# A change to a kernel

A Trainium2 kernel in raw Bass. Each change is traced through the code before it is run; then its result is given, and at the end why.

## The inputs

From the reference program:

~~~python
D_MODEL = 1024
BATCH = 1
SEQ = 1024
DEPTH = 1
D_MIX = D_MODEL
RET_HEADS = 8
RET_HEAD_DIM = 64
RET_WIDTH = RET_HEADS * RET_HEAD_DIM
RET_CHUNK = 128
ROPE_BASE = 10000.0
DSA_HEADS = 8
DSA_HEAD_DIM = 64
DSA_WIDTH = DSA_HEADS * DSA_HEAD_DIM
DSA_LATENT = 128
IDX_HEADS = 8
IDX_DIM = 64
IDX_TOPK_MAX = 256
Q_BLOCK = 128
PLE_DIM = 256
D_FF = -(-8 * D_MODEL // (3 * 256)) * 256
EPS = 1e-6
IN_COLS = 4 * RET_WIDTH + DSA_WIDTH + DSA_LATENT + IDX_HEADS * IDX_DIM + IDX_DIM + IDX_HEADS
kernel_name = "hymba_style_retention_dsa_hybrid"
_drawn_inputs = setup_inputs
def setup_inputs(seed: int = 0) -> dict:
    key = jax.random.key(seed)
    ks = jax.random.split(key, 24)
    f32 = jnp.float32
    def nrm(k, shape, fan_in):
        return jax.random.normal(k, shape, f32) * (fan_in ** -0.5)
    def gain(k, shape):
        return 1.0 + 0.02 * jax.random.normal(k, shape, f32)
    def bias(k, shape):
        return 0.02 * jax.random.normal(k, shape, f32)
    L = DEPTH
    x = jax.random.normal(ks[0], (BATCH, SEQ, D_MODEL), f32)
    p = jax.random.normal(ks[1], (DEPTH, BATCH, SEQ, PLE_DIM), f32)
    offsets = jax.random.randint(ks[2], (BATCH, 1), 0, 1024, dtype=jnp.int32)
    positions = offsets + jnp.arange(SEQ, dtype=jnp.int32)[None, :]
    return {
        "x": x,
        "p": p,
        "positions": positions,
        "pre_mix_g": gain(ks[3], (L, D_MODEL)),
        "w_in": nrm(ks[4], (L, D_MODEL, IN_COLS), D_MODEL),
        "ret_norm_g": gain(ks[5], (L, RET_HEADS, RET_HEAD_DIM)),
        "ret_norm_b": bias(ks[6], (L, RET_HEADS, RET_HEAD_DIM)),
        "kv_norm_g": gain(ks[7], (L, DSA_LATENT)),
        "idx_k_norm_g": gain(ks[8], (L, IDX_DIM)),
        "idx_k_norm_b": bias(ks[9], (L, IDX_DIM)),
        "w_uk": nrm(ks[10], (L, DSA_HEADS, DSA_HEAD_DIM, DSA_LATENT), DSA_HEAD_DIM),
        "w_uv": nrm(ks[11], (L, DSA_HEADS, DSA_LATENT, DSA_HEAD_DIM), DSA_LATENT),
        "w_out": nrm(ks[12], (L, D_MIX, D_MODEL), D_MIX),
        "post_mix_g": gain(ks[13], (L, D_MODEL)),
        "pre_ffn_g": gain(ks[14], (L, D_MODEL)),
        "w_ffn_gate": nrm(ks[15], (L, D_MODEL, D_FF), D_MODEL),
        "w_ffn_up": nrm(ks[16], (L, D_MODEL, D_FF), D_MODEL),
        "w_ffn_down": nrm(ks[17], (L, D_FF, D_MODEL), D_FF),
        "post_ffn_g": gain(ks[18], (L, D_MODEL)),
        "w_ple_up": nrm(ks[19], (L, PLE_DIM, D_MODEL), PLE_DIM),
        "w_ple_gate": nrm(ks[20], (L, D_MODEL, D_MODEL), D_MODEL),
        "ple_norm_g": gain(ks[21], (L, D_MODEL)),
    }
def setup_inputs(seed=0):
    import zlib
    import numpy as np
    out = dict(_drawn_inputs(seed))
    spreads = {}
    factors = {'ret_norm_g': 20.082,
     'ret_norm_b': 19.814,
     'kv_norm_g': 5.943,
     'idx_k_norm_g': 3.347,
     'idx_k_norm_b': 3.91,
     'post_mix_g': 3.679,
     'pre_ffn_g': 3.819,
     'post_ffn_g': 19.524,
     'ple_norm_g': 23.85}
    for name, (base, spread) in spreads.items():
        noise = np.random.default_rng([zlib.crc32(name.encode()), seed]).standard_normal(out[name].shape)
        drawn = base * np.exp(spread * noise) if base else spread * noise
        out[name] = __import__('jax').numpy.asarray(drawn.astype(out[name].dtype))
    for name, factor in factors.items():
        out[name] = (out[name] * factor).astype(out[name].dtype)
    return out
~~~

## The kernel

This version passes the check below. Parts that the changes do not touch are left out, as marked.

~~~python
from contextlib import ExitStack
import numpy as np
import concourse.bass as bass
from concourse import mybir
F32 = mybir.dt.float32
F32R = mybir.dt.float32r
I32 = mybir.dt.int32
ALU = mybir.AluOpType
ACT = mybir.ActivationFunctionType
AX = mybir.AxisListType
P = 128
S = 1024
D = 1024
RT = S // P
# ... lines 15 to 17 left out
NP = H // 2
# ... lines 19 to 42 left out
    return np.tile(inv_freq, (P, 1)), np.eye(P, dtype=np.float32), scales
# ... lines 44 to 48 left out
def build(nc, x, p, positions, pre_mix_g, w_in, ret_norm_g, ret_norm_b, kv_norm_g, idx_k_norm_g,
# ... lines 50 to 55 left out
    def sb(name, shape, at, dt=F32):
# ... lines 57 to 59 left out
    TAB = sb("tab", [P, P], 0)
    ID = TAB[:, :]
# ... lines 62 to 75 left out
    at = 0
# ... lines 77 to 110 left out
    ST = [sb(f"st{i}", [P, 256], 36 + i) for i in range(3)]
# ... lines 112 to 115 left out
    Y = sb("y", [P, RT, P], 12)
    RG = sb("rg", [P, 512], 16)
    RB = sb("rb", [P, 512], 18)
    YRT = [sb(f"yrt{i}", [P, S], a) for i, a in enumerate((168, 192.5, 196.5, 200.5))]
# ... lines 120 to 124 left out
    YRH = [sb(f"yrh{i}", [P, S], a, F32R) for i, a in enumerate((32, 68, 116, 120))]
# ... lines 126 to 165 left out
    HBP = [sb(f"hbp{i}", [P, 2, 512], a) for i, a in enumerate((136, 108))]
    HBX = sb("hbx", [P, 4, S], 12)
    HB = [[HBX[:, 2 * j:2 * j + 2, 512:S] for j in range(2)],
# ... lines 169 to 173 left out
    RWB = [sb(f"rb{i}", [P, 512], a[1]) for i, a in enumerate(RING)]
    AL = [sb(f"al{i}", [P, 512], a[0], F32R) for i, a in enumerate(RING)]
    BL = [sb(f"bl{i}", [P, 512], a[1], F32R) for i, a in enumerate(RING)]
    AH = [sb(f"ah{i}", [P, 512], a[2], F32R) for i, a in enumerate(RING)]
    BH = [sb(f"bh{i}", [P, 512], a[3], F32R) for i, a in enumerate(RING)]
    FO = sb("fo", [P, 2, RT, 512], 12)
    FO0 = sb("fo0", [P, RT, 512], 28)
    FO1 = sb("fo1", [P, RT, 512], 12)
    WG = sb("wg", [P, KT, 2, D], 76, F32R)
    WGR = sb("wgr", [P, KT, 2, D], 76)
    WUR = sb("wur", [P, 2, D], 156)
    WUH = sb("wuh", [P, 2, D], 148, F32R)
    WUL = sb("wul", [P, 2, D], 156, F32R)
    PTR = sb("ptr", [P, 2, S], 180)
    PTH = sb("pth", [P, 2, S], 44, F32R)
    PTL = sb("ptl", [P, 2, S], 52, F32R)
    XS = [[sb(f"xs{i}{j}", [P, 512], a) for j, a in enumerate(b)] for i, b in enumerate(((164, 166), (10, 74)))]
    X2H = [sb(f"x2h{i}", [P, KT, P], a, F32R) for i, a in enumerate((180, 196))]
    X2L = [sb(f"x2l{i}", [P, KT, P], a, F32R) for i, a in enumerate((184, 200))]
    GPF2 = sb("gpf2", [P, D], 140)
    GPL = sb("gpl", [P, D], 144)
    UU = [sb("uu0", [P, D], 172), sb("uu1", [P, D], 176)]
    SGG = sb("sgg", [P, D], 2)
    JK2 = sb("jk2", [P, 512], 204)
    JF = sb("jf", [P, D], 6)
    SMF = sb("smf", [P, 64], 206.25)
    PS = ctx.enter_context(nc.psum_tensor("ps", [P, 8 * 512], F32))
    def bank(i, n=512):
        return PS[:, 512 * i:512 * i + n]
    names = """a_sq v_var p_rs v_xn t_xt a_xh v_xl v_ang a_trig a_whi v_qlo a_kh v_kl p_wlo t_unit a_ev
        v_link p_link v_nrm p_nrs t_nt a_nt t_ix a_rl v_acc p_caus v_mask p_tri p_rot
        t_rb a_rb t_sc a_st p_st t_ro a_o a_silu p_zero v_lnv p_lnr v_y t_yr a_yrt
        t_lg v_lm a_ex t_tp a_tp t_pv a_ots t_ms a_ms v_ms a_mss p_mr x1_made a_fss p_fr fn_made
        a_fth v_ftl v_ts v_tl v_ws v_hs v_wt move_wt a_gh v_gl t_gu a_sg v_ht a_dhh v_dhl t_dn a_fo v_fo
        a_wgh v_wgl a_pth v_ptl a_sqs v_wv p_wr v_x2 t_x2 a_x2h v_x2l t_gt t_em a_sig v_u v_uv p_ur
        v_out load_tab load_pos load_const load_gin load_gain load_wuk load_wo
        load_retg load_pn t_kb a_qhi p_gm st_x1 t_m0 a_m0 mix_sum load_mx p_yl v_yl v_wol""".split()
    s = {n: sem(n) for n in names}
    load_x = [sem(f"load_x{i}") for i in range(RT)]
    load_raw = [sem(f"load_raw{i}") for i in range(4)]
    load_w0 = [sem(f"load_w0{i}") for i in range(2)]
    st_ret = [sem(f"st_ret{i}") for i in range(2)]
    st_m0 = [sem(f"st_m0{i}") for i in range(2)]
    st_out = [sem(f"st_out{i}") for i in range(2)]
    load_rp = [[sem(f"load_rp{i}{h}") for h in "ab"] for i in range(2)]
    load_xr = [sem(f"load_xr{i}") for i in range(2)]
    load_wr = [sem(f"load_wr{i}") for i in range(2)]
    load_dr = [sem(f"load_dr{i}") for i in range(6)]
    st_h = [sem(f"st_h{i}") for i in range(2)]
    load_wg = [sem(f"load_wg{i}") for i in range(2)]
    load_xs = [sem(f"load_xs{i}") for i in range(2)]
    NCH = 7
    block = ctx.enter_context(nc.Block())
    def pair(j, n=1024):
        return PS[:, 1024 * j:1024 * j + n]
    def raw_slot(n):
        return n if n < KT else n % 4
    def raw_count(n):
        return 16 * ((n - KT) // 4 + 1)
    def width(c):
        return SMALL if c == 0 else 512
    def unit_width(g):
        return 512 - B0 * P if KT <= g < KT + 4 else width(g // KT)
    IX0, ITEMS, PER = 2 * KT, (RT - B0) * H, 3
    def items(g):
        return range(max(0, (g - IX0) * PER), min(ITEMS, (g - IX0 + 1) * PER)) if g >= IX0 else range(0)
    EARLY, BETWEEN, AHEAD_ROUNDS, MIX_ROUNDS = 28, (2, 0, 0, 2), 7, 14
    BESIDE = {0: 2, 1: 4, 2: 5, 3: 6, 4: 8, 5: 9, 6: 9}
    beside = [(RT - 3, n) for n in range(EARLY + sum(BETWEEN), ROUNDS)]
    beside += [(b, n) for b in (RT - 2, RT - 1) for n in range(ROUNDS)]
    assert sum(BESIDE.values()) == len(beside) - AHEAD_ROUNDS - MIX_ROUNDS
    assert all(AHEAD_ROUNDS + MIX_ROUNDS + sum(BESIDE[i] for i in range(b)) >= sum(c[0] <= b for c in beside) for b in range(RT - 3, RT))
    def rounds_beside(t):
        b, h = divmod(t, H)
        m = BESIDE.get(b, 0)
        return (h + 1) * m // H - h * m // H
    HALF = (slice(0, HD), slice(HD, P))
    def query_cols(g):
        return slice(0, 512 - B0 * P) if g < KT + 4 else slice(512 - B0 * P, S - B0 * P)
    KEYS_AT = KT + 5
    LAST = NCH * KT
    YR_LAG = 3
    RAHEAD = 3
    RO_LAG = 2
    WO_HI_AT = (11, 14, 17, 20)
    YR_LO_AT = (24, 26, 28, 29)
    STEPS = RT * H
    ADD_LAG, SQ_LAG, FN_LAG, FT_LAG = 9, 10, 11, 12
    LATE = {RT - 1: 0, RT - 2: 2}
    TAIL = FT_LAG + 1
    def at_block(t, lag):
        b, h = divmod(t - lag, H)
        return b if h == H - 1 and 0 <= b < RT else None
    def ret_pair_due(n):
        hp, r = divmod(n - YR_LAG, RT)
        return hp - 2 if r == 0 and 2 <= hp < NP else None
    def at_late(t, lag):
        return next((b for b in range(RT) if t == b * H + H - 1 + lag + LATE.get(b, 5)), None)
    def at_half(t, lag):
        g, h = divmod(t - lag, 4)
# ... lines 274 to 280 stand in the diff
        if at_block(t, 7) is not None:
            tp_use.append(("mx", at_block(t, 7)))
        if 2 <= t <= STEPS + 1:
            tp_use.append(("tr", t - 2))
        if at_late(t, FT_LAG) is not None:
            tp_use.append(("ft", at_late(t, FT_LAG)))
        if at_block(t, 6) is not None:
            ms_use.append(("yt", at_block(t, 6)))
        if at_half(t, 4) is not None:
            ms_use.append(("y", at_half(t, 4)))
    tp_at = {u: n for n, u in enumerate(tp_use)}
    ms_at = {u: n for n, u in enumerate(ms_use)}
    def ms_read(n):
        v = sum(u[0] == "y" for u in ms_use[:n])
        return n - v, v
    ROWS_IN_TURN = (4, 5, 6, 7, 0, 1, 2, 3)
    squares = ([("fo0", r) for r in range(4)] + [("fo1", r) for r in range(4, RT)] + [("fo0", r) for r in range(4, RT)] +
               [("fo1", r) for r in range(4)] + [("u", i) for i in range(RT)])
    sq_at = {u: n + 1 for n, u in enumerate(squares)}
    PROLOGUE = ((0, 0), (1, 0), (0, 1), (1, 1))
    G0 = 2
    PRODUCTS = (1, 6, 5, 7, 2, 4, 3)
    def gu_at(g, m):
        return len(PROLOGUE) + len(PRODUCTS) * (g - G0) + PRODUCTS.index(m) + 1
    def split_at(g, part):
        return G0 + 3 * (g - G0) + part + 1
    def sums_at(g, i):
        return 4 * (g - G0) + i
    act_use = [("silu", *u) for u in PROLOGUE]
    dve_use = [("hidden", *u) for u in PROLOGUE]
    for g in range(G0, FT + 1):
        if g > G0:
            act_use.append(("sg2", g - 1))
            dve_use += [("c12", g - 1), ("h2", g - 1)]
# ... lines 315 to 356 left out
    def _(sp):
# ... lines 358 to 360 left out
        def proj_weights(n):
# ... lines 362 to 371 left out
            else:
                src = w[:, 0:4 * 512].rearrange("p (g c) -> p g c", g=4)[:, :, (c - 2) * P:(c - 1) * P]
                sp.dma_start(dst[:, :].rearrange("p (g c) -> p g c", g=4), src).then_inc(sm, 16)
# ... lines 375 to 408 left out
        for hp in range(NP):
            for i in range(2):
                sp.wait_ge(st_ret[i], 16 * 4 * (hp + 1))
            if hp == 1:
                sp.wait_ge(s["t_unit"], LAST)
                for dst, g in ((RG, ret_norm_g), (RB, ret_norm_b)):
                    sp.dma_start(dst[:, :], g[0:1].rearrange("a h d -> a (h d)").to_broadcast([P, 512]))\
                      .then_inc(s["load_retg"], 16)
# ... lines 417 to 435 left out
        for b in range(RT):
            sp.wait_ge(s["a_m0"], b + 1)
# ... lines 438 to 445 left out
        def load_mix(b):
            sp.dma_start(MXS[:, :], mix_dram[b * P:(b + 1) * P, :]).then_inc(s["load_mx"], 16)
        load_mix(0)
        def gate_up(g):
            for j, w in enumerate((w_ffn_gate, w_ffn_up)):
                src = w[0].rearrange("(k p) f -> p k f", p=P)[:, :, tile_of(g) * P:(tile_of(g) + 1) * P]
                sp.dma_start(RAWS[g % 2][:, j, :, :], src).then_inc(load_wr[g % 2], 16)
        for b in range(RT):
# ... lines 454 to 461 left out
            if b + 1 < RT:
                sp.wait_ge(s["a_mss"], b + 1)
                sp.wait_ge(s["p_gm"], b + 1)
                load_mix(b + 1)
            sp.wait_ge(s["x1_made"], b + 1)
            sp.dma_start(x1_dram[b * P:(b + 1) * P, :], XR[b % 2][:, :]).then_inc(s["st_x1"], 16)
            if b + 2 < RT:
                sp.wait_ge(s["st_x1"], 16 * (b + 1))
# ... lines 470 to 487 left out
        def down(n):
# ... lines 489 to 503 left out
            src = h_dram[phi + i][:, half, :] if kind == "h" else hs_dram[phi, i][:, half, :]
            sp.dma_start(RWA[n % DRING][:, :], src).then_inc(load_dr[n % DRING], 16)
            kind, i, dh = DOWN_COLS[m]
            if kind == "w":
                src = w_ffn_down[0, (phi + i) * P:(phi + i + 1) * P, dh * 512:(dh + 1) * 512]
            else:
                src = wt_dram[phi, i]
            sp.dma_start(RWB[n % DRING][:, :], src).then_inc(load_dr[n % DRING], 16)
# ... lines 512 to 526 left out
        for n in range(DRING, DSTEPS):
# ... lines 528 to 530 left out
            if n == 9:
                sp.wait_ge(st_h[1], sums_stored(FH - 2))
                sp.dma_start(PTR[:, :, :], p[0, 0].rearrange("(k q) c -> q k c", q=P)).then_inc(s["load_pn"], 16)
# ... lines 534 to 552 left out
    def _(pe):
# ... lines 554 to 557 left out
        def keep_clock(i, n):
            for _ in range(n):
                pe.transpose(bank(i, P), ID, ID)
        pe.wait_ge(s["load_tab"], 16)
        keep_clock(1, 16)
        def row_transposes(r):
# ... lines 564 to 566 left out
            for k in range(KT):
                m = pe.transpose(pair(1 + r % 2)[:, k * P:(k + 1) * P], XN[r][:, k * P:(k + 1) * P], ID)
# ... lines 569 to 571 left out
        def key_transposes():
            pe.wait_ge(s["v_nrm"], 2)
            pe.wait_ge(s["v_xl"], RT)
            for r in range(RT):
                m = pe.transpose(pair(1)[:, r * P:(r + 1) * P], KN[:, r, :], ID)
            m.then_inc(s["t_nt"], 1)
        def indexer_scores(n):
# ... lines 579 to 584 left out
            for k0 in range(0, keys, 512):
                k1 = min(k0 + 512, keys)
                for key in (KH, KL):
                    m = pe.matmul(pair(1 + n % 2)[:, k0:k1], QS[:, h, (b - B0) * P:(b - B0 + 1) * P], key[:, k0:k1],
                                  start=(key is KH), stop=(key is KL))
            m.then_inc(s["t_ix"], 1)
        def unit(g):
# ... lines 592 to 596 left out
            pe.wait_ge(s["v_xl"], min(g + 1, RT))
            o = bank(g % 2, unit_width(g))
            hi, lo = WBH[c % 2], WBL[c % 2]
            todo = list(items(g))
            for k in range(KT):
                if todo and k in (1, 4, 7):
                    indexer_scores(todo.pop(0))
                if u == 0:
                    pe.wait_ge(s["p_wlo"], c * KT + k + 1)
                if c in (1, 6):
                    m, half = u % 4, u // 4
                    cs, rs = slice(m * P, (m + 1) * P), slice(half * 512 + 512 - unit_width(g), (half + 1) * 512)
                    last = mm3(o, hi[:, k, cs], lo[:, k, cs], XTH[:, k, rs], XTL[:, k, rs], k == 0, k == KT - 1)
                else:
                    rs = slice(u * P, (u + 1) * P)
                    last = mm3(o, XTH[:, k, rs], XTL[:, k, rs], hi[:, k, 0:width(c)], lo[:, k, 0:width(c)],
                               k == 0, k == KT - 1)
            last.then_inc(s["t_unit"], 1)
        for r in range(RT + 2):
            if r < RT:
                row_transposes(r)
            if r >= 2:
                unit(r - 2)
        for g in range(KT, LAST):
            unit(g)
            if g == KEYS_AT:
                key_transposes()
        def pair_bank(n):
            hp, r = divmod(n, RT)
            if r % (RT // 2) == 0:
                pe.wait_ge(load_rp[hp % 2][2 * r // RT], 16 * (hp // 2 + 1))
            if n == 0:
                keep_clock(6, 6)
# ... lines 630 to 637 stand in the diff
            if r < RT - 1:
                if 1 <= n <= RAHEAD:
                    keep_clock(6, 4)
                if n >= 1:
                    pe.wait_ge(s["a_rb"], n)
                v01 = rp[:, r, RV:RV + 384].rearrange("p (h c) -> p h c", h=2)[:, :, 0:HD]
                m = pe.matmul(bank(7, P), rp[:, r, P:2 * P], v01, start=(r == 0), stop=True, skip_group_check=(r > 0))
            m.then_inc(s["t_rb"], 1)
        def scores(n):
            hp, r = divmod(n, RT)
            pe.wait_ge(s["a_rb"], n + 1)
            if n >= 2:
                pe.wait_ge(s["a_st"], n - 1)
# ... lines 651 to 657 stand in the diff
            hp, r = divmod(n, RT)
            pe.wait_ge(s["p_st"], n + 1)
            if n == 0:
                pe.wait_ge(s["p_zero"], 4)
            if n >= 1:
                pe.wait_ge(s["a_o"], n)
            o = bank(6, P)
            pe.matmul(o, QKT[hp % 2][:, r, 0:P], RST[hp % 2][:, r, :], start=True, stop=False)
            for h in range(2):
                m = pe.matmul(o, ST[n % 3][:, h * P:(h + 1) * P], RP[hp % 2][:, r, RV + h * P:RV + (h + 1) * P],
                              start=False, stop=(h == 1))
# ... lines 669 to 677 stand in the diff
        for n in range(NP * RT + RO_LAG):
            if n + RAHEAD < NP * RT:
                pair_bank(n + RAHEAD)
            if n < NP * RT:
                scores(n)
            if n >= RO_LAG:
                ret_out(n - RO_LAG)
            if ret_pair_due(n) is not None:
                ret_transpose(ret_pair_due(n))
        def tp_free(use):
            if tp_at[use] >= 1:
                pe.wait_ge(s["a_tp"], tp_at[use])
        def ms_free(use):
            a, v = ms_read(ms_at[use])
            if a:
                pe.wait_ge(s["a_ms"], a)
            if v:
                pe.wait_ge(s["v_ms"], v)
        def head_keys(h):
            if h == 0:
                pe.wait_ge(s["load_wuk"], 16 * 2)
                pe.wait_ge(s["a_nt"], 1)
            if h < 4:
                pe.wait_ge(s["a_m0"], RT // 2 + h + 1)
            else:
                pe.wait_ge(s["v_kl"], 1 + 1 + (0, 2, 1, 4)[h - 4])
            for k0 in range(0, S, 512):
                m = pe.matmul(pair(KEYS_PAIR[h])[:, k0:k0 + 512], WUK[:, h, :, :].rearrange("p j d -> p (j d)"),
                              CKVT[:, k0:k0 + 512], start=True, stop=True)
            m.then_inc(s["t_kb"], 1)
        def logits(t):
            b, h = divmod(t, H)
            if h == 0:
                pe.wait_ge(s["v_qlo"], KT + b + 1)
# ... lines 712 to 718 left out
            for k0 in range(0, keys, 512):
                k1 = min(k0 + 512, keys)
                o = pair(t % 2)[:, k0:k1]
# ... lines 722 to 724 left out
        def prob_transposes(t):
# ... lines 726 to 728 left out
            for j in range(b + 1):
                m = pe.transpose(pair(2)[:, j * P:(j + 1) * P], LM[t % 3][:, j * P:(j + 1) * P], ID)
            m.then_inc(s["t_tp"], 1)
        def prob_values(t):
# ... lines 733 to 736 left out
            for j in range(b + 1):
                m = pe.matmul(bank(6)[:, (h % 4) * P:(h % 4 + 1) * P], CKV[:, j, :], PT[t % 2][:, j * P:(j + 1) * P],
                              start=(j == 0), stop=(j == b))
            m.then_inc(s["t_pv"], 1)
        def head_values(g):
# ... lines 742 to 745 left out
            for hh in range(4):
                m = pe.matmul(bank(7)[:, hh // 2 * P:(hh // 2 + 1) * P], OTS[g % 2][:, hh * P:(hh + 1) * P],
                              WUV[:, 4 * (g % 2) + hh, :], start=(hh % 2 == 0), stop=(hh % 2 == 1))
            m.then_inc(s["t_ms"], 1)
        def y_transposes(b):
            ms_free(("yt", b))
            for k in range(NP):
                m = pe.transpose(bank(7)[:, k * P:(k + 1) * P], YD[:, k * P:(k + 1) * P], ID)
            m.then_inc(s["t_ms"], 1)
        def pair_outputs_transposes(hp):
            pe.wait_ge(s["v_y"], hp + 1)
            if hp == NP - 2:
                pe.wait_ge(s["a_st"], NP * RT)
            else:
                pe.wait_ge(s["a_nt"], 1)
            for r in range(RT):
                m = pe.transpose(pair(YR_PAIR[hp])[:, r * P:(r + 1) * P], Y[:, r, :], ID)
                if r == RT - 1 or r == 3 and hp == NP - 1:
                    m.then_inc(s["t_yr"], 1)
        def retention_mix(b, ks):
            if 0 in ks:
                if b == 0:
                    pe.wait_ge(s["v_wol"], NP)
                    pe.wait_ge(s["p_yl"], 2 * (NP - 2))
                elif b == 1:
                    pe.wait_ge(s["a_o"], NP * RT)
                elif b == 3:
                    pe.wait_ge(s["v_yl"], 2)
                elif b >= 4:
                    pe.wait_ge(s["a_m0"], b - 3)
            if b == 0 and 2 in ks:
                pe.wait_ge(s["p_yl"], 2 * (NP - 1))
            if b == 0 and NP - 1 in ks:
                pe.wait_ge(s["v_yl"], 1)
            rs = slice(b * P, (b + 1) * P)
            for k in ks:
                for dh in range(2):
                    ds = slice(dh * 512, (dh + 1) * 512)
                    m = mm3(pair(MIX_PAIR[b])[:, ds], YRH[k][:, rs], YRL[k][:, rs], WOH[:, k, ds], WOL[:, k, ds],
                            k == 0, k == ks[-1], 0 not in ks)
            if NP - 1 in ks:
                m.then_inc(s["t_m0"], 1)
        def out_projection(b):
# ... lines 789 to 792 left out
            for k in range(NP):
                for dh in range(2):
                    m = pe.matmul(pair(2)[:, dh * 512:(dh + 1) * 512], YDT[:, k, :],
                                  WO[:, k, dh * 512:(dh + 1) * 512], start=(k == 0), stop=(k == NP - 1))
            m.then_inc(s["t_tp"], 1)
        def ffn_transposes(b):
# ... lines 799 to 803 left out
            for k in range(KT):
                m = pe.transpose(pair(FT_PAIR[b])[:, k * P:(k + 1) * P], FN[:, k * P:(k + 1) * P], ID)
            m.then_inc(s["t_tp"], 1)
        pe.wait_ge(s["a_yrt"], NP - 2)
        pe.wait_ge(s["a_rb"], NP * RT)
        for r in range(RT):
            m = pe.transpose(pair(0)[:, r * P:(r + 1) * P], CKV[:, r, :], ID)
# ... lines 811 to 828 left out
        def gate_up_half(slot, half, first=False, parts=(0, 1)):
            order = [(k, j) for k in range(KT) for j in parts] if first else [(k, j) for j in parts for k in range(KT)]
            for k, j in order:
                if first and j == 0:
                    pe.wait_ge(s["v_ftl"], half * KT + k + 1)
                m = mm3(bank(4 * slot + 2 * half + j), WH[slot][:, j, k, :], WL[slot][:, j, k, :],
# ... lines 835 to 882 left out
        def product(g, m):
            product_waits(g, m)
            ah, al, bh, bl = product_operands(g, m)
            o = bank({1: 0, 2: 0, 5: 2, 3: 2, 6: 4, 7: 4, 4: 4}[m] + g % 2)
# ... lines 887 to 890 left out
        for t in range(STEPS + TAIL):
            if t < STEPS:
                logits(t)
            if at_block(t, 7) is not None:
# ... lines 895 to 899 left out
            if 3 <= t <= STEPS + 2 and at_block(t, 7) is None:
                prob_values(t - 3)
            if at_half(t, 4) is not None:
                head_values(at_half(t, 4))
            if at_block(t, 6) is not None:
# ... lines 905 to 912 left out
            if at_late(t, FT_LAG) is not None:
# ... lines 914 to 942 left out
        def down(n):
# ... lines 944 to 946 left out
            for r in (0, 2, 1, 3) if n == 0 else range(4):
# ... lines 948 to 950 left out
                ins = mm3(bank(DOWN_BANK[m] + r), AH[i][:, rs], AL[i][:, rs], BH[i][:, :], BL[i][:, :],
# ... lines 952 to 954 left out
        def x2_transposes(i):
# ... lines 956 to 960 left out
            for k in range(KT):
                src = FO[:, k // 4, ROWS_IN_TURN[i], k % 4 * P:(k % 4 + 1) * P]
                m = pe.transpose(pair(2 + i % 2)[:, k * P:(k + 1) * P], src, ID)
            m.then_inc(s["t_x2"], 1)
        def gate(i):
# ... lines 966 to 970 left out
            for dh in range(2):
# ... lines 972 to 974 left out
                for k in range(KT):
                    m = mm3(pair(0)[:, ds], X2H[i % 2][:, k, :], X2L[i % 2][:, k, :], WG[:, k, 0, ds], WG[:, k, 1, ds],
                            k == 0, k == KT - 1)
            m.then_inc(s["t_gt"], 1)
        def embed(i):
# ... lines 980 to 987 left out
            for dh in range(2):
                ds = slice(dh * 512, (dh + 1) * 512)
                for k in range(2):
                    m = mm3(pair(1)[:, ds], PTH[:, k, rs], PTL[:, k, rs], WUH[:, k, ds], WUL[:, k, ds], k == 0, k == 1)
# ... lines 992 to 1002 left out
    def _(act):
        sc = nc.scalar
        def square(r):
# ... lines 1006 to 1008 left out
            sc.activation(pair(3), XN[r][:, :], ACT.Square, accum_out=cols["ss0"][:, r:r + 1]).then_inc(s["a_sq"], 1)
        def x_hi(r):
            act.wait_ge(s["t_xt"], r + 1)
            sc.copy(XTH[:, :, r * P:(r + 1) * P], pair(1 + r % 2).rearrange("p (k c) -> p k c", k=KT))\
              .then_inc(s["a_xh"], 1)
        def w_hi(n):
# ... lines 1015 to 1022 left out
            sc.copy(WBH[c % 2][:, k, 0:w], RAW[raw_slot(n)][:, 0:w]).then_inc(s["a_whi"], 1)
        def evacuate(g):
            c, u = divmod(g, KT)
            act.wait_ge(s["t_unit"], g + 1)
            o = bank(g % 2)
            m, half = u % 4, u // 4
            if c == 1:
                for h, j in enumerate(HALF):
                    ins = sc.copy(QS[j, 2 * m + h, query_cols(g)], bank(g % 2, unit_width(g))[j, :])
            elif c == 6:
                ins = sc.copy(AQ[:, m, half * 512:(half + 1) * 512], o)
            elif c == 0:
                ins = sc.copy(AC[:, u, :], o[:, 0:SMALL])
            else:
# ... lines 1037 to 1047 left out
                sc.copy(v01, o[:, 2 * P:3 * P].rearrange("p (h c) -> p h c", h=2))
                ins = sc.copy(STG[n % 2][:, RG_:RG_ + P], o[:, 3 * P:4 * P])
# ... lines 1050 to 1062 left out
        for g in range(KT, 2 * KT):
            w_hi(g + KT)
            evacuate(g)
            if g == KT:
                act.wait_ge(s["v_ang"], 1)
                sc.activation(SIN[:, :, :], ANR[:, :, :], ACT.Sin).then_inc(s["a_trig"], 1)
                sc.activation(COS[:, :, :], ANK[:, :, :], ACT.Sin).then_inc(s["a_trig"], 1)
            if g == KEYS_AT:
                act.wait_ge(s["t_nt"], 1)
                sc.copy(KH[:, :], pair(1)).then_inc(s["a_kh"], 1)
        def relu_scores(n):
            o = pair(1 + n % 2, (B0 + n // H + 1) * P)
            act.wait_ge(s["t_ix"], n + 1)
            sc.activation(o, o, ACT.Relu).then_inc(s["a_rl"], 1)
        for g in range(2 * KT, LAST):
            for n in items(g):
                relu_scores(n)
            if g + KT < LAST:
                w_hi(g + KT)
            evacuate(g)
        def read_pair_bank(n):
            hp, r = divmod(n, RT)
            act.wait_ge(s["t_rb"], n + 1)
            if r == 0 and hp < 2:
                act.wait_ge(s["p_zero"], 3 + hp)
            if r == 0 and hp >= 2:
                act.wait_ge(s["t_ro"], RT * (hp - 1))
            ins = sc.copy(QKT[hp % 2][:, r, :], bank(n % 2, 2 * P))
            if r < RT - 1:
                for h, j in enumerate(HALF):
                    ins = sc.copy(RST[hp % 2][j, r + 1, j], bank(7, P)[j, j])
            ins.then_inc(s["a_rb"], 1)
        def read_scores(n):
# ... lines 1096 to 1104 stand in the diff
                act.wait_ge(s["v_y"], hp - 2)
            act.wait_ge(s["t_ro"], n + 1)
            sc.copy(O[hp % 3][:, r, :], bank(6, P)).then_inc(s["a_o"], 1)
        def ret_gate(hp):
            for half in range(2):
                act.wait_ge(load_rp[hp % 2][half], 16 * (hp // 2 + 1))
            if hp >= 2:
                act.wait_ge(s["v_y"], hp - 1)
            sc.activation(SGR[hp % 2][:, :, :], RP[hp % 2][:, :, RG_:RG_ + P], ACT.Silu).then_inc(s["a_silu"], 1)
        def read_ret(hp):
            if hp == 0:
                for i in range(2):
                    act.wait_ge(st_ret[i], 16 * 4 * NP)
            act.wait_ge(s["t_yr"], hp + 1)
            if hp < NP - 1:
                sc.copy(YRH[hp][:, :], pair(YR_PAIR[hp]))
                sc.copy(YRT[hp][:, :], pair(YR_PAIR[hp])).then_inc(s["a_yrt"], 1)
                return
            for half in range(2):
                act.wait_ge(s["t_yr"], NP + half)
                rs = slice(half * 512, (half + 1) * 512)
                sc.copy(YRH[hp][:, rs], pair(YR_PAIR[hp])[:, rs]).then_inc(s["a_yrt"], 1)
        def out_weights_hi(k):
            act.wait_ge(s["load_wo"], 16)
            sc.copy(WOH[:, k, :], WOR[:, k, :]).then_inc(s["a_whi"], 1)
        for n in range(RAHEAD):
            read_pair_bank(n)
        for n in range(NP * RT + RO_LAG):
            if n + RAHEAD < NP * RT:
                read_pair_bank(n + RAHEAD)
            if n < NP * RT:
                read_scores(n)
            if n >= RO_LAG:
                read_out(n - RO_LAG)
            if n % RT == (2 if n < 2 * RT else 6):
                ret_gate(n // RT)
            if n in WO_HI_AT:
                out_weights_hi(WO_HI_AT.index(n))
            if ret_pair_due(n) is not None:
                read_ret(ret_pair_due(n))
        def query_hi(b):
            if b == 0:
                act.wait_ge(s["a_ev"], LAST)
                act.wait_ge(s["t_ro"], RT * (NP - 1))
            if b >= 2:
                act.wait_ge(s["t_lg"], H * (b - 1))
            q = QST[b % 2][:, :, :].rearrange("p (m h) c -> p m h c", h=2)
            for h, j in enumerate(HALF):
                ins = sc.copy(q[j, :, h, :], AQ[j, :, b * P:(b + 1) * P])
            ins.then_inc(s["a_qhi"], 1)
        def head_keys_hi(h):
            act.wait_ge(s["t_kb"], h + 1)
            if h == 0:
                act.wait_ge(s["t_m0"], RT)
                act.wait_ge(s["v_y"], NP)
            sc.mul(KEYS_HI[h][:, :], pair(KEYS_PAIR[h]), HD ** -0.5).then_inc(s["a_kh"], 1)
# ... lines 1161 to 1170 left out
        def read_probs(t):
# ... lines 1172 to 1175 left out
            sc.copy(PT[t % 2][:, 0:keys], pair(2, keys)).then_inc(s["a_tp"], 1)
        def read_latent(g):
# ... lines 1178 to 1180 left out
            sc.copy(OTS[g % 2][:, :], bank(6)).then_inc(s["a_ots"], 1)
        def read_y(b):
# ... lines 1183 to 1185 left out
            sc.copy(YDT[:, :, :], bank(7).rearrange("p (k c) -> p k c", k=NP)).then_inc(s["a_ms"], 1)
        def read_mix(b):
# ... lines 1188 to 1192 left out
            sc.copy(MXA[:, :], pair(2)).then_inc(s["a_tp"], 1)
        def mix_square(b):
            act.wait_ge(s["mix_sum"], b + 1)
# ... lines 1196 to 1203 left out
        def read_ffn_rows(b):
            act.wait_ge(s["t_tp"], tp_at[("ft", b)] + 1)
            sc.copy(FTR[:, :, b * P:(b + 1) * P], pair(FT_PAIR[b]).rearrange("p (k c) -> p k c", k=KT)).then_inc(s["a_tp"], 1)
        def rows_hi(half, k):
            sc.copy(FTH[half][:, k, :], FTR[:, k, half * 512:(half + 1) * 512]).then_inc(s["a_fth"], 1)
        def second_gate_hi():
            act.wait_ge(load_wr[1], 32)
            act.wait_ge(s["v_lm"], STEPS)
            sc.copy(WH[1][:, :, :, :], RAWS[1][:, :, :, :]).then_inc(s["a_gh"], 1)
        def sum_rows_hi(i):
# ... lines 1214 to 1220 left out
            sc.copy(TH[i][:, :, :], TS[i][:, :, :]).then_inc(s["a_fth"], 1)
        def weights_hi(g, part):
            slot = g % 2
            if part == 0:
# ... lines 1225 to 1232 left out
                sc.copy(GH[slot][:, :, :], RAWS[slot][:, 0, :, :]).then_inc(s["a_gh"], 1)
            elif part == 1:
# ... lines 1235 to 1239 left out
                sc.copy(SSH[slot][:, :, :, :], SS[slot][:, :, :, :]).then_inc(s["a_gh"], 1)
            else:
# ... lines 1242 to 1248 left out
                sc.copy(UH[slot][:, :, :], RAWS[slot][:, 1, 4:KT, :]).then_inc(s["a_gh"], 1)
        def silu_gate(f, half):
# ... lines 1251 to 1254 left out
            sc.activation(SG[half][:, :], bank(4 * f + 2 * half), ACT.Silu).then_inc(s["a_sg"], 1)
        def first_term(g):
# ... lines 1257 to 1259 left out
            sc.copy(S1B[:, :], bank(g % 2)).then_inc(s["a_sg"], 1)
        def silu_first(g):
            act.wait_ge(s["t_gu"], gu_at(g, 2))
            act.wait_ge(s["v_ht"], ev_at[("h1", g - 1)] if g > G0 else 4)
            sc.activation(SG[0][:, :], bank(g % 2), ACT.Silu).then_inc(s["a_sg"], 1)
# ... lines 1265 to 1267 left out
        def first_gate_hi(j):
            act.wait_ge(load_wr[0], 32)
            ins = sc.copy(WH[0][:, j, :, :], WR0[j][:, :, :])
            if j == 1:
                ins.then_inc(s["a_gh"], 1)
        def read_retention_mix(b):
            act.wait_ge(s["t_m0"], b + 1)
            if b >= 2:
                act.wait_ge(st_m0[b % 2], 16 * (b // 2))
            sc.copy(M0S[b % 2][:, :], pair(MIX_PAIR[b])).then_inc(s["a_m0"], 1)
        act.wait_ge(s["t_nt"], 2)
        act.wait_ge(s["v_y"], NP - 1)
        sc.copy(CKVT[:, :], pair(0)).then_inc(s["a_nt"], 1)
# ... lines 1281 to 1287 left out
        for t in range(STEPS + TAIL):
            if at_block(t, 8) is not None:
# ... lines 1290 to 1292 left out
            if at_late(t, SQ_LAG - 1 if t < STEPS else SQ_LAG) is not None:
# ... lines 1294 to 1296 left out
            if at_block(t, 7) is not None:
# ... lines 1298 to 1300 left out
            if at_block(t, 6) is not None:
                read_y(at_block(t, 6))
            if at_half(t, 3) is not None:
# ... lines 1304 to 1306 left out
            if at_late(t, FT_LAG) is not None:
# ... lines 1308 to 1317 left out
        for k in range(KT):
            if k == 0:
                act.wait_ge(s["st_x1"], 16 * RT)
# ... lines 1321 to 1333 left out
        def down_hi(n):
# ... lines 1335 to 1343 left out
            sc.copy(AH[i][:, :], RWA[i][:, :]).then_inc(s["a_dhh"], 1)
            sc.copy(BH[i][:, :], RWB[i][:, :]).then_inc(s["a_dhh"], 1)
        def store_hidden(g):
            phi, j = divmod(g, 2)
            act.wait_ge(s["v_ht"], ev_at[("hidden", g, 1) if g < 2 else ("h2", g)])
            src = HBP[j][:, :, :] if phi == 0 else HB[phi % 2][j]
            act.dma_start(h_dram[tile_of(g)], src).then_inc(st_h[phi % 2], 16)
# ... lines 1351 to 1381 left out
        def square_into(use, src, col):
            if sq_at[use] >= 2:
                act.wait_ge(s["a_sqs"], sq_at[use] - 1)
            junk = JK2 if src.shape[1] == 512 else JF
            sc.activation(junk[:, :], src, ACT.Square, accum_out=SMF[:, col:col + 1]).then_inc(s["a_sqs"], 1)
# ... lines 1387 to 1396 left out
        def read_product(m, r):
# ... lines 1398 to 1400 left out
            sc.copy(FO[:, 0, 4 + r if m == 1 else r, :], bank(r)).then_inc(s["a_fo"], 1)
        def x2_hi(i):
# ... lines 1403 to 1407 left out
            sc.copy(X2H[i % 2][:, :, :], pair(2 + i % 2).rearrange("p (k c) -> p k c", k=KT)).then_inc(s["a_x2h"], 1)
        for n in range(4, DSTEPS):
# ... lines 1410 to 1414 left out
            if n == 10:
                act.wait_ge(load_wg[0], 16)
                sc.copy(WUH[:, :, :], WUR[:, :, :]).then_inc(s["a_wgh"], 1)
            if n in (14, 15):
                act.wait_ge(s["load_pn"], 16)
                act.wait_ge(s["move_wt"], wt_stored(FH - 2))
                sc.copy(PTH[:, n - 14, :], PTR[:, n - 14, :]).then_inc(s["a_pth"], 1)
# ... lines 1422 to 1430 left out
            if n - 3 in GATE_STEP:
                k = GATE_STEP.index(n - 3)
                act.wait_ge(load_wg[k % 2], 16 * (k // 2 + 2 - k % 2))
                sc.copy(WG[:, k, 0, :], WGR[:, k, 1, :]).then_inc(s["a_wgh"], 1)
# ... lines 1435 to 1438 left out
        for i in range(RT):
# ... lines 1440 to 1444 left out
            sc.activation(SGG[:, :], pair(0), ACT.Sigmoid).then_inc(s["a_sig"], 1)
# ... lines 1446 to 1450 left out
    def _(dve):
# ... lines 1452 to 1463 left out
        def x_lo(r):
            dve.wait_ge(s["a_xh"], r + 1)
            rs = slice(r * P, (r + 1) * P)
            v.tensor_tensor(XTL[:, :, rs], pair(1 + r % 2).rearrange("p (k c) -> p k c", k=KT),
                            XTH[:, :, rs].bitcast(F32), ALU.subtract).then_inc(s["v_xl"], 1)
        def query_lo(g):
            dve.wait_ge(s["a_ev"], g + 1)
            for h, (j, i) in enumerate(zip(HALF, HALF[::-1])):
                q = QS[:, 2 * (g % 4) + h, query_cols(g)]
                ins = v.tensor_tensor(q[i, :], bank(g % 2, unit_width(g))[j, :], q[j, :].bitcast(F32), ALU.subtract)
# ... lines 1474 to 1506 left out
        def key_norms(step):
# ... lines 1508 to 1535 left out
            elif step == 6:
                dve.wait_ge(s["a_kh"], 1)
                v.tensor_tensor(KL[:, :], pair(1), KH[:, :].bitcast(F32), ALU.subtract).then_inc(s["v_kl"], 1)
# ... lines 1539 to 1541 left out
        def add_head(n):
            b, h = B0 + n // H, n % H
            o, sc_b = pair(1 + n % 2, (b + 1) * P), SC[b - B0][:, :]
# ... lines 1545 to 1589 left out
        def ret_center(hp):
            o16 = O[hp % 3][:, :, :].rearrange("p r (h e) -> p (r h) e", h=2)
            t16 = PT1[:, :, :].rearrange("p r (h e) -> p (r h) e", h=2)
            if hp == 0:
                dve.wait_ge(s["load_retg"], 32)
# ... lines 1595 to 1601 left out
        def ret_scale(hp, step):
# ... lines 1603 to 1610 left out
            else:
# ... lines 1612 to 1614 left out
                v.tensor_tensor(Y[:, :, :], o, SGR[hp % 2][:, :, :], ALU.mult).then_inc(s["v_y"], 1)
        def last_ret_lo():
            for half in range(2):
                rs = slice(half * 512, (half + 1) * 512)
                dve.wait_ge(s["a_yrt"], NP + half)
                v.tensor_tensor(YRL[NP - 1][:, rs], pair(YR_PAIR[NP - 1])[:, rs], YRH[NP - 1][:, rs].bitcast(F32),
                                ALU.subtract).then_inc(s["v_yl"], 1)
        def out_weights_lo(k):
            dve.wait_ge(s["a_whi"], LAST + k + 1)
            v.tensor_tensor(WOL[:, k, :], WOR[:, k, :], WOH[:, k, :].bitcast(F32), ALU.subtract)\
             .then_inc(s["v_wol"], 1)
# ... lines 1626 to 1634 left out
        for hp in range(NP):
# ... lines 1636 to 1645 left out
        def query_parts(b):
            dve.wait_ge(s["a_qhi"], b + 1)
# ... lines 1648 to 1651 left out
        def head_keys_lo(h):
            dve.wait_ge(s["a_kh"], 1 + h + 1)
            j = HALF[h % 2]
            v.scalar_tensor_tensor(KEYS_LO[h // 2][j, :], pair(KEYS_PAIR[h])[j, :], HD ** -0.5,
# ... lines 1656 to 1662 left out
        def mask_logits(t):
# ... lines 1664 to 1674 left out
            v.tensor_tensor_reduce(LM[t % 3][:, 0:keys], pair(t % 2, keys), mask, -1.0, 3.0e38, ALU.add, ALU.min,
                                   cols["nmax"][:, t % 4:t % 4 + 1]).then_inc(s["v_lm"], 1)
        def read_head_values(g):
# ... lines 1678 to 1684 left out
            v.tensor_tensor(YD[:, half * 256:(half + 1) * 256].rearrange("p (h e) -> p h e", h=4),
                            bank(7, 256).rearrange("p (h e) -> p h e", h=4),
# ... lines 1687 to 1692 left out
        def add_retention_mix(b):
            dve.wait_ge(s["a_tp"], tp_at[("mx", b)] + 1)
            dve.wait_ge(s["load_mx"], 16 * (b + 1))
            v.tensor_tensor(MXS[:, :], MXA[:, :], MXS[:, :], ALU.add).then_inc(s["mix_sum"], 1)
# ... lines 1697 to 1721 left out
        def hidden(f, half):
            n = PROLOGUE.index((f, half))
            dve.wait_ge(s["a_sg"], n + 1)
            v.tensor_tensor(HBP[f][:, half, :], SG[half][:, :], bank(4 * f + 2 * half + 1),
# ... lines 1726 to 1787 left out
        def row_half(name, g):
            a, b, c = bank(g % 2), bank(2 + g % 2), bank(4 + g % 2)
# ... lines 1790 to 1826 left out
        for t in range(STEPS + TAIL):
# ... lines 1828 to 1831 left out
            if at_half(t, 5) is not None:
# ... lines 1833 to 1835 left out
            if at_block(t, ADD_LAG) == RT - 1:
                dve.wait_ge(s["mix_sum"], at_block(t, ADD_LAG) + 1)
# ... lines 1838 to 1933 left out
        def read_sum(m, r):
            dve.wait_ge(s["t_dn"], acc_at(m, r))
            o = bank(DOWN_BANK[m] + r)
# ... lines 1937 to 1969 left out
        def x2_lo(i):
            dve.wait_ge(s["a_x2h"], i + 1)
            v.tensor_tensor(X2L[i % 2][:, :, :], pair(2 + i % 2).rearrange("p (k c) -> p k c", k=KT),
# ... lines 1973 to 2007 left out
        for i in range(RT):
# ... lines 2009 to 2014 left out
            v.tensor_tensor(UU[i % 2][:, :], pair(1), SGG[:, :], ALU.mult).then_inc(s["v_u"], 1)
# ... lines 2016 to 2030 left out
    def _(pool):
# ... lines 2032 to 2037 left out
        def rsqrt(dst, src):
            n = src.shape[1]
            return g_.tensor_tensor(dst, src, cols["half"][:, 0:n], ALU.pow)
# ... lines 2041 to 2066 left out
        def causal(b):
            pool.wait_ge(s["v_acc"], H * (b - B0 + 1))
            diag = SC[b - B0][:, b * P:(b + 1) * P]
            g_.affine_select(out=diag, in_=diag, compare_op=ALU.is_ge, fill=NONCAUSAL if b > B0 else -NONCAUSAL, base=0,
                             pattern=[[-1, P]], channel_multiplier=1).then_inc(s["p_caus"], 1)
        def rotate(n):
            r = n % RT
            st = STG[n % 2]
            pool.wait_ge(s["a_ev"], 2 * KT + n + 1)
            if n == 0:
                pool.wait_ge(s["a_trig"], 2)
            else:
                pool.wait_ge(s["p_rot"], n)
            x8 = st[:, 0:256].rearrange("p (g c) -> p g c", c=32)
            x4, a4, b4 = (a.rearrange("p (g a c) -> p g a c", a=2, c=32) for a in (st[:, 0:256], RT1[:, :], RT2[:, :]))
            cos8 = COS[:, r, :].unsqueeze(1).to_broadcast([P, 8, 32])
            sin4 = SIN[:, r, :].unsqueeze(1).to_broadcast([P, 4, 32])
            g_.tensor_tensor(RT1[:, :].rearrange("p (g c) -> p g c", c=32), x8, cos8, ALU.mult)
            g_.tensor_tensor(b4[:, :, 0, :], x4[:, :, 1, :], sin4, ALU.mult)
            link(g_.tensor_tensor(b4[:, :, 1, :], x4[:, :, 0, :], sin4, ALU.mult))
            g_.tensor_tensor(x4[:, :, 0, :], a4[:, :, 0, :], b4[:, :, 0, :], ALU.subtract)
            g_.tensor_tensor(x4[:, :, 1, :], a4[:, :, 1, :], b4[:, :, 1, :], ALU.add).then_inc(s["p_rot"], 1)
        for g in range(2 * KT, LAST):
            if g + KT < LAST:
                w_lo(g + KT)
            if g < 6 * KT:
                rotate(g - 2 * KT)
            for n in items(g):
                if n % H == H - 1:
                    causal(B0 + n // H)
        def causal_scores(n):
            pool.wait_ge(s["a_st"], n + 1)
            st = ST[n % 3][:, :].rearrange("p (h i) -> p h i", h=2)
            g_.affine_select(out=st, in_=st, compare_op=ALU.is_ge, fill=0.0, base=0,
                             pattern=[[0, 2], [1, P]], channel_multiplier=-1).then_inc(s["p_st"], 1)
        def ret_lo(hp, half):
            pool.wait_ge(s["a_yrt"], hp + 1)
            rs = slice(half * 512, (half + 1) * 512)
            g_.tensor_tensor(YRL[hp][:, rs], YRT[hp][:, rs], YRH[hp][:, rs].bitcast(F32), ALU.subtract)\
              .then_inc(s["p_yl"], 1)
        pool.wait_ge(s["t_unit"], LAST)
        for i in range(2):
            g_.memset(RST[i][:, :, :], 0.0).then_inc(s["p_zero"], 1)
# ... lines 2110 to 2116 stand in the diff
                ret_lo(*divmod(YR_LO_AT.index(n), 2))
        for half in range(2):
            ret_lo(NP - 2, half)
        pool.wait_ge(s["v_lnv"], NP)
        rsqrt(cols["rsn"], cols["vn"]).then_inc(s["p_lnr"], 1)
        pool.wait_ge(s["t_m0"], RT)
        g_.memset(WUV[:, :, :], 0.0).then_inc(s["p_zero"], 1)
        def row_scale(dst, v, ss, b):
            g_.tensor_scalar(cols[v][:, b:b + 1], cols[ss][:, b:b + 1], 1.0 / D, EPS, ALU.mult, ALU.add)\
              .then_inc(s["p_link"], 1)
            made[0] += 1
            pool.wait_ge(s["p_link"], made[0])
            return rsqrt(cols[dst][:, b:b + 1], cols[v][:, b:b + 1])
        for b in range(RT):
            xr = XR[b % 2][:, :]
            if b < RT - 1:
                pool.wait_ge(s["a_tp"], tp_at[("mx", b)] + 1)
                pool.wait_ge(s["load_mx"], 16 * (b + 1))
                if b == 0:
                    pool.wait_ge(s["load_gain"], 32)
                g_.tensor_tensor(MXS[:, :], MXA[:, :], MXS[:, :], ALU.add).then_inc(s["mix_sum"], 1)
                pool.wait_ge(s["mix_sum"], b + 1)
                g_.tensor_tensor(MXA[:, :], MXS[:, :], GPO[:, :], ALU.mult).then_inc(s["p_gm"], 1)
            pool.wait_ge(s["a_mss"], b + 1)
            row_scale("rsm", "vm", "ssm", b).then_inc(s["p_mr"], 1)
            if b < RT - 1:
                pool.wait_ge(s["p_mr"], b + 1)
                pool.wait_ge(s["p_gm"], b + 1)
                link(g_.tensor_scalar(MXA[:, :], MXA[:, :], cols["rsm"][:, b:b + 1], 1.0, ALU.mult, ALU.mult))
                pool.wait_ge(load_xr[b % 2], 16 * (b // 2 + 1))
                g_.tensor_tensor(xr, xr, MXA[:, :], ALU.add).then_inc(s["x1_made"], 1)
                pool.wait_ge(s["x1_made"], b + 1)
                if b >= 1:
# ... lines 2150 to 2195 left out
~~~

## The check

Each version is built for the chip and then run in the instruction-level simulator with its race detector on. The run must end, and the outputs must be finite and agree with the reference within bounds. A version can fail by a data race, a semaphore race, a deadlock, NaN or inf, wrong values, a read of memory that it has not written, or a refusal by the build. The simulator fills memory that was never written with NaN and refuses most reads of bytes that still belong to an earlier tile.

## Change 1, to the kernel above

~~~diff
--- before.py
+++ after.py
@@ -274,7 +274,7 @@
         return g if h == 3 and 0 <= g < 2 * RT else None
     KEYS_PAIR = (2, 3, 1, 0, 2, 1, 3, 2)
     FT_PAIR = [2] * (RT - 1) + [3]
-    YR_PAIR = (0, 0, 1, 0)
+    YR_PAIR = (2, 2, 1, 0)
     MIX_PAIR = (2, 3, 1, 0, 2, 3, 1, 0)
     tp_use, ms_use = [], []
     for t in range(STEPS + TAIL):
@@ -630,8 +630,6 @@
                 pe.wait_ge(s["a_ev"], LAST)
             if n >= 2:
                 pe.wait_ge(s["a_rb"], n - 1)
-            if ret_pair_due(n - RAHEAD - 1) is not None:
-                pe.wait_ge(s["a_yrt"], ret_pair_due(n - RAHEAD - 1) + 1)
             rp, o = RP[hp % 2], bank(n % 2)
             pe.transpose(o[:, 0:P], rp[:, r, 0:P], ID)
             m = pe.transpose(o[:, P:2 * P], rp[:, r, P:2 * P], ID)
@@ -651,7 +649,7 @@
             for h in range(2):
                 j = slice(HD * h, HD * h + HD)
                 qk = QKT[hp % 2]
-                m = pe.matmul(bank(2 + 2 * (n % 2) + h, P), qk[j, r, P:2 * P], qk[j, r, 0:P],
+                m = pe.matmul(bank(2 + n % 2)[:, h * P:(h + 1) * P], qk[j, r, P:2 * P], qk[j, r, 0:P],
                               start=True, stop=True)
             m.then_inc(s["t_sc"], 1)
         def ret_out(n):
@@ -669,9 +667,10 @@
             m.then_inc(s["t_ro"], 1)
         def ret_transpose(hp):
             pe.wait_ge(s["v_y"], hp + 1)
-            pe.wait_ge(s["a_rb"], min((hp + 2) * RT + YR_LAG + RAHEAD + 1, NP * RT))
+            if hp >= 1:
+                pe.wait_ge(s["a_yrt"], hp)
             for r in range(RT):
-                m = pe.transpose(pair(0)[:, r * P:(r + 1) * P], Y[:, r, :], ID)
+                m = pe.transpose(pair(YR_PAIR[hp])[:, r * P:(r + 1) * P], Y[:, r, :], ID)
             m.then_inc(s["t_yr"], 1)
         for n in range(RAHEAD):
             pair_bank(n)
@@ -1096,9 +1095,7 @@
             act.wait_ge(s["t_sc"], n + 1)
             if n >= 3:
                 act.wait_ge(s["t_ro"], n - 2)
-            b0 = 1024 * (1 + n % 2)
-            src = PS[:, b0:b0 + 1024].rearrange("p (h i) -> p h i", h=2)[:, :, 0:P]
-            sc.copy(ST[n % 3][:, :].rearrange("p (h i) -> p h i", h=2), src).then_inc(s["a_st"], 1)
+            sc.copy(ST[n % 3][:, :], bank(2 + n % 2, 2 * P)).then_inc(s["a_st"], 1)
         def read_out(n):
             hp, r = divmod(n, RT)
             if r == 0 and hp >= 3:
@@ -2110,7 +2107,7 @@
         for n in range(NP * RT):
             hp, r = divmod(n, RT)
             causal_scores(n)
-            if r == RT - 2 and hp >= 1:
+            if r == 5 and hp >= 1:
                 pool.wait_ge(s["v_lnv"], hp)
                 rsqrt(cols["rsn"], cols["vn"]).then_inc(s["p_lnr"], 1)
             if n in YR_LO_AT:
~~~

### Trace

1. The hunks in order.
 - `YR_PAIR = (0, 0, 1, 0)` becomes `(2, 2, 1, 0)`: retention pairs 0 and 1 move from banks 0-1 to banks 4-5.
 - `pair_bank` loses its wait on `a_yrt`, which guarded banks 0-1.
 - `scores` moves from `bank(2 + 2 * (n % 2) + h, P)` to `bank(2 + n % 2)[:, h * P:(h + 1) * P]`: two heads share bank 2 or 3.
 - `ret_transpose` loses its `a_rb` wait, gains `a_yrt >= hp` for `hp >= 1`, and writes `pair(YR_PAIR[hp])`.
 - `read_scores` reads `bank(2 + n % 2, 2 * P)` into `ST[n % 3]`, one contiguous run.
 - Pool's `rsqrt` moves from r = 6 to r = 5.

2. When does `ret_transpose` run? `divmod(n - 3, 8)` with r = 0 and hp of 2 or 3 gives n = 19 (pair 0) and n = 27 (pair 1). Pairs 2 and 3 go through `pair_outputs_transposes`, whose `YR_PAIR` entries 1 and 0 are unchanged.
 ACT's `read_ret(0)` and `read_ret(1)` both read `pair(YR_PAIR[hp])`, now `pair(2)`, for both copies. Writer and reader agree on banks 4-5.

3. Are banks 4-5 free at n = 19? Old `scores` with odd n wrote them. The new one writes bank 2 for even n and bank 3 for odd n: n = 0 bank 2, n = 1 bank 3, n = 18 bank 2, n = 31 bank 3. Inside the retention loop `pair_bank` uses banks 0, 1 and 7, `ret_out` bank 6, and `keep_clock` bank 6.
 Earlier users are the indexer scores in `pair(1 + n % 2)`, read by ACT and by DVE's `add_head`. The transposes wait on `v_y >= 1`, which comes later on the DVE than `add_head`, and ScalarE and VectorE queues are strict FIFO by the Trainium skill's PSUM page. No other retention-loop user of banks 4-5 remains in the printed code.

4. Do the two transposes collide with each other's reads? At n = 27 PE waits `a_yrt >= 1`. The increment sits on the second copy of `read_ret(0)`, so both copies of pair 0 precede the overwrite.
 After the loop, `pe.wait_ge(s["a_yrt"], NP - 2)` with NP = 4 requires both `read_ret` calls done. `retention_mix(0, ...)` then writes `pair(2)` and, for k = 0, additionally waits `p_yl >= 4`. That access closes on `a_yrt >= 2`.

5. Does removing the `pair_bank` wait expose banks 0-1? It protected `pair(0)` between the Y transposes and `read_ret`. Nothing writes Y transposes to banks 0-1 within the loop now.
 `pair_bank(n)` keeps `a_rb >= n - 1` for bank n % 2. Before the CKV transposes into `pair(0)`, PE waits `a_rb >= 32`, so all evacuations of banks 0-1 are done.
 The `a_rb` wait removed from `ret_transpose` asked for 23 at n = 19 and 31 at n = 27. ACT issues `read_pair_bank(22)` and `read_pair_bank(30)` before the corresponding `read_ret`, so ACT's own destination order does not change.

6. Can the new waits hang? At n = 27 PE waits `a_yrt >= 1`. ACT issues `read_ret(0)` at its own n = 19, needing `t_yr >= 1` and stored `st_ret`. PE issued that transpose at n = 19. The old code demanded the same count sooner, at `pair_bank(23)`, during loop step n = 20. No cycle arises.

7. Pool at r = 5 runs at n = 13, 21 and 29, waiting `v_lnv >= 1, 2, 3`. The producers need outputs through n = 7, 15 and 23. `ret_out(7)` is issued at PE step 9 and needs `p_st >= 8`; Pool has already issued 14 causal passes at n = 13. The same offsets hold for 21 and 29.
 At n = 29 the `rsqrt` now precedes `ret_lo(1, 1)`; that still waits `a_yrt >= 2`, whose transpose at PE step 27 needs `v_y >= 2`, hence `p_lnr >= 2` from n = 21. The printed dependencies close. The body of `ret_center` is partly left out; nothing is claimed about it.

8. Shapes in `read_scores`: source `bank(2 + n % 2, 2 * P)` is 128 x 256 fp32, 1 KiB of a 2 KiB bank. Destination `ST` is 128 x 256. Head h lands at columns h * 128, the layout `causal_scores` and `ret_out` expect.
 Reuse: `scores(n)` waits `a_st >= n - 1`, so `read_scores(n - 2)` from the same bank is done. For n = 2 that is one copy, of bank 2; for n = 31 it is 30 copies. ACT's read against PE's next write is ordered.

9. Does the second `start=True` damage head 0? It clears written-bits over the whole bank for the quadrants written, not data. Each head is a single matmul with `stop=True` and no later accumulation, so columns 0:128 keep their values. This suspicion closes on `start=True, stop=True`.

10. Can the two matmuls of one `scores(n)` be in flight together? The operands are `qk[j, r, P:2 * P]` and `qk[j, r, 0:P]` with `j = slice(HD * h, HD * h + HD)`. HD is 64 by `RET_HEAD_DIM` and by `HALF`. Head 0 contracts over partitions 0-63, head 1 over 64-127: K = 64 each, starting at rows 0 and 64 of the array. These are two different row tiles. Both outputs have 128 partitions, so all four quadrants.
 In the old code n = 0 wrote banks 2 and 3, and n = 1 banks 4 and 5: one bank per row tile. In the new code n = 0 writes columns 0:128 and 128:256 of bank 2, and n = 1 does so in bank 3. Between h = 0 and h = 1 there is no wait; only the second matmul increments `t_sc`.

11. Does PE queue order save this? MATMULs start and complete in program order, but matmuls on different row groups run concurrently, starting about 4 ns apart. The Trainium skill's PSUM page states that different row tiles may not access one bank at the same time and software must synchronise them; disjoint columns do not help, and it measured `PSUM_COLLISION` at four or more fp32 columns per matmul. Here each writes 128 columns.
 The other multi-matmul groups printed, such as `ret_out` and `head_values`, use the full 128 partitions, so they are not such a pair. `scores` is.

12. Is it hidden by a neighbour? Before h = 0 come `a_rb` and `a_st` waits; after h = 1 comes `ret_out` into bank 6. No instruction stands between the two heads, so the pattern repeats for all 32 values of n.

13. Weighing: banks 4-5, the `a_yrt` handshake, the copy layout and Pool's earlier `rsqrt` all close. The one finding is the pair of row-tiled matmuls into bank 2 or 3 with nothing between them, first met at n = 0. The arithmetic itself would be right if the simulator only followed queue order on PE; that is the remaining route to a pass. The forecast is a PSUM bank conflict.

Verdict before the run: it fails with a data race (chance of passing: 36 in 100).

### Result

The version failed with a data race.

~~~text
PsumBankConflict: PSUM bank conflict (core 0): PE WRITE(ps) and the earlier PE WRITE(ps) both use PSUM bank 2, partitions 0-31, and nothing orders them: the earlier instruction is PE instruction #1641 and engine PE is only synchronized with PE instructions through #1633. PSUM collision: two Tensor Engine matmuls from different row tiles (stationary operands at SBUF partitions 0 and 64, tiling mode 64x128) write the same PSUM bank quadrant (partitions 0-127 and 0-127) without ordering. The PE array runs different row tiles of one tiling mode concurrently; on trn2 this is NRT error 1004 (PSUM_COLLISION) at 4 or more fp32 columns per matmul and silently wrong sums at 1-2 columns.
Prior Instruction I-3013 :  PE Matmult wait:S[a_rb]>=1 out=[dt.float32@ps_set+1024:[[4096, 128], [1, 128]]] in=[dt.float32@qkt0_104_set:[[2048, 64], [1, 128]], dt.float32@qkt0_104_set+128:[[2048, 64], [1, 128]]] start_tensor_calc=True stop_tensor_calc=True tile_size=(64, 128) tile_position=(0, 0) 
Current Instruction I-3014 :  PE Matmult out=[dt.float32@ps_set+1152:[[4096, 128], [1, 128]]] in=[dt.float32@qkt0_104_set+131072:[[2048, 64], [1, 128]], dt.float32@qkt0_104_set+131200:[[2048, 64], [1, 128]]] start_tensor_calc=True stop_tensor_calc=True tile_size=(64, 128) tile_position=(64, 0)  update:S[t_sc]++1
~~~

## Trying a fix

Step 10 already found it: I-3013 and I-3014 are heads 0 and 1 of `scores(0)`, at SBUF partitions 0 and 64, writing columns at +1024 and +1152 of bank 2. A repair must make head 1 wait for head 0's completion; `t_sc`, counted per head, does so without giving up banks 4-5.

~~~diff
--- before.py
+++ after.py
@@ -650,7 +650,9 @@
                 j = slice(HD * h, HD * h + HD)
                 qk = QKT[hp % 2]
+                if h == 1:
+                    pe.wait_ge(s["t_sc"], 2 * n + 1)
                 m = pe.matmul(bank(2 + n % 2)[:, h * P:(h + 1) * P], qk[j, r, P:2 * P], qk[j, r, 0:P],
                               start=True, stop=True)
-            m.then_inc(s["t_sc"], 1)
+                m.then_inc(s["t_sc"], 1)
         def ret_out(n):
             hp, r = divmod(n, RT)
@@ -1093,5 +1095,5 @@
             ins.then_inc(s["a_rb"], 1)
         def read_scores(n):
-            act.wait_ge(s["t_sc"], n + 1)
+            act.wait_ge(s["t_sc"], 2 * (n + 1))
             if n >= 3:
                 act.wait_ge(s["t_ro"], n - 2)
~~~

Head 1 of `scores(n)` now waits for count 2n + 1, which head 0 supplies, and `read_scores(n)` waits for both heads at 2n + 2. The same bank's next use, `scores(n + 2)`, still waits for `a_st >= n + 1`, so it follows both. The last count is 64. The new risks are a left-out reader of `t_sc`, which is unlikely, and a fault in the move to banks 4-5 or in Pool's earlier `rsqrt` that the conflict hid. A pass is likely. Chance of passing: 85 in 100.

The patched version passed the check.

The run confirms that the patched version passes, though not on a chip. The wait on `t_sc` cures the fault and gives up the overlap of the two heads' matmuls; the move to banks 4-5 and the contiguous copy stay. The try's "must" is too strong: a bank for each head, as in the kernel before the change, would need no wait. No run tested Pool's earlier `rsqrt` alone. "columns at +1024 and +1152 of bank 2": those are offsets into `ps`; the heads start at columns 0 and 128. No left-out reader of `t_sc` broke the run.

## Why change 1 failed

The deciding rule is in the message and in the Trainium skill's PSUM page: different row tiles may not access one bank at the same time, and software must order them. Issue order on the queue is not enough. Before the change `bank(2 + 2 * (n % 2) + h, P)` gave each head its own bank, so no wait was needed.

A chip would meet the fault too: each matmul writes 128 fp32 columns, and the message names error 1004 at four or more.

The trace in hindsight. The forecast was right. Step 10 decided it by deriving row tiles 0 and 64 from HD = 64, and step 11 supplied the bank rule.

Step 12 is false in part: "Before h = 0 come `a_rb` and `a_st` waits; after h = 1 comes `ret_out` into bank 6". The `a_st` wait needs `n >= 2` and `ret_out` needs `n >= RO_LAG`, which is 2. For n = 0 and 1 there is only the `a_rb` wait, and `pair_bank` of the next trip follows. The unordered pair stands for all 32 n.

Step 3 is incomplete where it says "Earlier users are the indexer scores": the row transposes with odd `r` also write banks 4-5 through `pair(1 + r % 2)`, and `x_hi` and `x_lo` read them.

The result settles step 13's doubt whether the checker follows only PE queue order. Step 7 left `ret_center` open, its body being partly left out. The failing run stopped at n = 0; the patched version ran on through the Y transposes in banks 4-5 and Pool's earlier `rsqrt`, and no further fault showed.

To carry over. When a change packs several matmul outputs into one PSUM bank, compare the start partitions and K of the stationary operands. Matmuls from different row tiles of one tiling mode, such as K = 64 halves at partitions 0 and 64, need separate banks, or a wait or an explicit drain between them, where their outputs share a 32-partition quadrant of the bank, disjoint columns notwithstanding.
